# A change to a kernel

A Trainium2 kernel in raw Bass. Each change is traced through the code before it is run; then its result is given, and at the end why.

## The inputs

From the reference program:

~~~python
D_MODEL = 2048
BATCH = 1
SEQ = 256
DEPTH = 1
CHUNK = 64
EPS = 1e-6
POOL_WIDTH = 1024
POOL_WINDOWS = (2, 4, 8, 16)
N_POOL_GROUPS = 4
POOL_GROUP = POOL_WIDTH // N_POOL_GROUPS
N_Q_HEADS = 16
N_KV_HEADS = 4
HEAD_DIM = 64
ATTN_WIDTH = N_Q_HEADS * HEAD_DIM
KV_WIDTH = N_KV_HEADS * HEAD_DIM
WINDOW = 128
WINDOW_CHUNKS = WINDOW // CHUNK
CONV_WIDTH = 1024
CONV_KERNEL = 31
N_BRANCHES = 3
IN_SPLITS = (POOL_WIDTH, POOL_WIDTH, ATTN_WIDTH, KV_WIDTH, KV_WIDTH, ATTN_WIDTH,
             CONV_WIDTH, CONV_WIDTH, CONV_WIDTH, N_BRANCHES * D_MODEL)
IN_WIDTH = 2 * POOL_WIDTH + 2 * ATTN_WIDTH + 2 * KV_WIDTH + 3 * CONV_WIDTH + N_BRANCHES * D_MODEL
kernel_name = "hybrid_pool_swa_conformer_parallel"
_drawn_inputs = setup_inputs
def setup_inputs(seed: int = 0) -> dict:
    key = jax.random.key(seed)
    ks = jax.random.split(key, 20)
    f32 = jnp.float32
    def nrm(k, shape, scale):
        return jax.random.normal(k, shape, f32) * scale
    L, D = DEPTH, D_MODEL
    return {
        "x": nrm(ks[0], (BATCH, SEQ, D), 1.0),
        "c": nrm(ks[1], (BATCH, D), 1.0),
        "norm_g": 1.0 + nrm(ks[2], (L, D), 0.05),
        "w_ada": nrm(ks[3], (L, D, 3 * D), 0.5 * D ** -0.5),
        "b_ada": nrm(ks[4], (L, 3 * D), 0.01),
        "w_in": nrm(ks[5], (L, D, IN_WIDTH), D ** -0.5),
        "pool_w": nrm(ks[6], (L, N_POOL_GROUPS, POOL_GROUP, POOL_GROUP), POOL_GROUP ** -0.5),
        "pool_scale": 1.0 + nrm(ks[7], (L, POOL_WIDTH), 0.1),
        "attn_sink": nrm(ks[8], (L, N_Q_HEADS), 1.0),
        "conv_dw": nrm(ks[9], (L, CONV_KERNEL, CONV_WIDTH), CONV_KERNEL ** -0.5),
        "conv_dw_b": nrm(ks[10], (L, CONV_WIDTH), 0.01),
        "conv_ln_g": 1.0 + nrm(ks[11], (L, CONV_WIDTH), 0.05),
        "conv_ln_b": nrm(ks[12], (L, CONV_WIDTH), 0.01),
        "conv_pw": nrm(ks[13], (L, CONV_WIDTH, CONV_WIDTH), CONV_WIDTH ** -0.5),
        "w_branch_pool": nrm(ks[14], (L, POOL_WIDTH, D), POOL_WIDTH ** -0.5),
        "w_branch_attn": nrm(ks[15], (L, ATTN_WIDTH, D), ATTN_WIDTH ** -0.5),
        "w_branch_conv": nrm(ks[16], (L, CONV_WIDTH, D), CONV_WIDTH ** -0.5),
        "w_out": nrm(ks[17], (L, D, D), D ** -0.5),
        "final_g": 1.0 + nrm(ks[18], (D,), 0.05),
    }
def setup_inputs(seed=0):
    import zlib
    import numpy as np
    out = dict(_drawn_inputs(seed))
    spreads = {}
    factors = {'norm_g': 6.072,
     'b_ada': 8.0,
     'pool_scale': 5.814,
     'attn_sink': 8.0,
     'conv_dw_b': 64.0,
     'conv_ln_g': 49.522,
     'conv_ln_b': 200.0}
    for name, (base, spread) in spreads.items():
        noise = np.random.default_rng([zlib.crc32(name.encode()), seed]).standard_normal(out[name].shape)
        drawn = base * np.exp(spread * noise) if base else spread * noise
        out[name] = __import__('jax').numpy.asarray(drawn.astype(out[name].dtype))
    for name, factor in factors.items():
        out[name] = (out[name] * factor).astype(out[name].dtype)
    return out
~~~

## The kernel

This version passes the check below. Parts that the changes do not touch are left out, as marked.

~~~python
import concourse.bass as bass
from concourse import mybir
from contextlib import ExitStack
P = 128
D_MODEL, SEQ = 2048, 256
TH = SEQ // P
KT = D_MODEL // P
COLS = 512
PK = 4
RING = 4
EPS = 1e-6
BRANCH = 1024
BT = BRANCH // P
TAPS = 31
HEADS, KV_HEADS, HEAD_DIM = 16, 4, 64
GROUP = HEADS // KV_HEADS
CHUNK = 64
WINDOWS = (2, 4, 8, 16)
PAD = 16
SLOT = TAPS - 1 + SEQ
COL_POOL_U, COL_POOL_Z, COL_Q, COL_KV, COL_ATTN_Z = 0, 1024, 2048, 3072, 3584
COL_CONV_A, COL_CONV_B, COL_CONV_Z, COL_GATES = 4608, 5632, 6656, 7680
MASKED = -1e30
V_NORM_G, V_B_ADA, V_POOL_SCALE, V_DW_B, V_LN_G, V_LN_B, V_ROWS = 0, 16, 64, 72, 80, 88, 96
CHUNKS = [("a0", 4), ("b0", 4), ("a1", 4), ("b1", 4), ("u0", 4), ("u1", 4), ("zp0", 4), ("zp1", 4),
# ... lines 26 to 30 left out
OPEN = ("a0", "b0", "a1", "b1", "u0", "u1", "zp0")
QUARTERS = 4
WIDTH = len(OPEN)
OPENING = WIDTH * QUARTERS
STAY = 2
NUM, CHUNK_OF, END = {}, {}, {}
_m, _n = 0, 0
for _name, _pieces in CHUNKS:
    for _i in range(_pieces):
# ... lines 40 to 44 left out
        NUM[_name] = _n
        _n += 1
M_END = _m
LOADS = []
for _i in range(4):
    LOADS += [("shift", 0, _i), ("scale", 0, _i)]
for _k in range(QUARTERS):
    for _j in range(WIDTH):
        LOADS += [("weights", WIDTH * _k + _j, 0)]
        if _k + 1 < QUARTERS and 2 <= _j < 6:
            LOADS += [("shift", _k + 1, _j - 2), ("scale", _k + 1, _j - 2)]
GATE_AFTER = (112, 113, 115, 116, 118, 119, 121, 122, 124, 125, 127, 128, 130, 131, 133, 134)
# ... lines 57 to 60 left out
LOAD_OF = {load: g for g, load in enumerate(LOADS)}
RAWS = 6
SLOT_OF, BEFORE = [], []
# ... lines 64 to 69 left out
def load_of(m):
    return LOAD_OF["weights", m, 0]
def landed(g):
    return 16 * sum(s == SLOT_OF[g] for s in SLOT_OF[:g + 1])
def shifts(g):
    return sum(load[0] == "shift" for load in LOADS[:g + 1])
def raws(g):
    return g + 1 - shifts(g)
TAPS_AT = {m: 4 for m in range(26, 88)}
QUAD = 32
def program(nc, a, out):
    F32 = mybir.dt.float32
    F32R = mybir.dt.float32r
    ALU = mybir.AluOpType
    ACT = mybir.ActivationFunctionType
    AX = mybir.AxisListType.X
    HALF = D_MODEL // 2
    base = 16512
    KB = 1024
    def at(name, shape, dt, offset):
        return nc.alloc_sbuf_tensor_at(name, shape, dt, offset=base + offset)
    act_h = at("act_h", [P, KT, SEQ], F32R, 0)
    act_l = at("act_l", [P, KT, SEQ], F32R, 16 * KB)
    wh = at("wh", [P, RING, PK, COLS], F32R, 32 * KB)
    wl = at("wl", [P, RING, PK, COLS], F32R, 64 * KB)
    raw = [at(f"raw{s}", [P, PK, COLS], F32, offset * KB) for s, offset in enumerate((96, 104, 112, 120, 128, 184))]
    square_out = at("square_out", [P, D_MODEL], F32, 144 * KB)
    h_tmp = at("h_tmp", [P, PK, SEQ], F32, 136 * KB)
    x_chan = at("x_chan", [P, KT, SEQ], F32, 144 * KB)
    x_tok = at("x_tok", [P, TH, D_MODEL], F32, 160 * KB)
    ada_sums = at("ada_sums", [P, COLS], F32, 176 * KB)
    shift_rows = at("shift_rows", [P, COLS], F32, 178 * KB)
# ... lines 102 to 138 left out
    ident = at("ident", [P, P], F32, 200 * KB)
    ones = at("ones", [P, P], F32, 200 * KB + 512)
    vec = at("vec", [P, V_ROWS], F32, 201 * KB)
# ... lines 142 to 145 left out
    small = at("small", [P, 128], F32, 201 * KB + 6016)
# ... lines 147 to 153 left out
    mod_scale = small[:, 52:56]
    mod_shift = small[:, 56:60]
# ... lines 156 to 162 left out
    out_sum = small[:, 90:92]
    x_var = small[:, 92:94]
    newton = small[:, 94:96]
    pick = small[:, 96:97]
    ctx = ExitStack()
    with ctx:
        def bank(name, shape):
            return ctx.enter_context(nc.psum_tensor(name, shape, F32))
        def sem(name):
            return ctx.enter_context(nc.semaphore(name))
        acc = [bank("acc_even", [P, TH, COLS]), bank("acc_odd", [P, TH, COLS])]
        pa = bank("side_a", [P, 2 * COLS])
        pb = bank("side_b", [P, 2 * COLS])
        pa_tok = pa[:, :].rearrange("p (h c) -> p h c", h=TH)
        pb_tok = pb[:, :].rearrange("p (h c) -> p h c", h=TH)
        x_loaded, vec_loaded, tap_loaded = sem("x_loaded"), sem("vec_loaded"), sem("tap_loaded")
        c_loaded, sink_loaded, pool_w_loaded = sem("c_loaded"), sem("sink_loaded"), sem("pool_w_loaded")
        gate_b_loaded, x_res_loaded, final_loaded = sem("gate_b_loaded"), sem("x_res_loaded"), sem("final_loaded")
        stored = sem("stored")
        loaded = [sem(f"loaded_{s}") for s in range(RAWS)]
        high_done = sem("high_done")
        raw_done = sem("raw_done")
        shift_done = sem("shift_done")
        used = sem("used")
        acc_free = [sem("acc_even_free"), sem("acc_odd_free")]
        pool_chain, dve_chain = sem("pool_chain"), sem("dve_chain")
        ident_ready, consts_ready, pads_ready = sem("ident_ready"), sem("consts_ready"), sem("pads_ready")
        counts_ready = sem("counts_ready")
        vec_t, vec_ready, c_ready = sem("vec_transposed"), sem("vec_ready"), sem("c_ready")
        c_spread, pick_ready = sem("c_spread"), sem("pick_ready")
        part_copied, part_added, part_done = sem("part_copied"), sem("part_added"), sem("part_done")
        part_silu = sem("part_silu")
        var_ready, root_ready = sem("var_ready"), sem("root_ready")
        x_squared, x_scaled = sem("x_squared"), sem("x_scaled")
        x_t, x_copied = sem("x_transposed"), sem("x_copied")
        shift_copied = sem("shift_copied")
        mod_t, mod_ready = sem("mod_transposed"), sem("mod_ready")
        h_full, h_high, h_ready = sem("h_full"), sem("h_high"), sem("h_ready")
# ... lines 201 to 226 left out
        x_rows = a["x"][0].rearrange("(h p) n -> p h n", p=P)
        out_rows = out[0].rearrange("(h p) n -> p h n", p=P)
        SOURCE = {"a0": (w_in, COL_CONV_A), "a1": (w_in, COL_CONV_A + COLS), "b0": (w_in, COL_CONV_B),
# ... lines 230 to 242 left out
        def freed(name):
            return acc_free[NUM[name] % 2], NUM[name] // 2 + 1
        def sums_of(name):
            return acc[NUM[name] % 2] if name in NUM else pa_tok
        PARTS = WIDTH - STAY
        part_banks = [pa[:, 0:COLS], pa[:, COLS:2 * COLS], pb[:, COLS:2 * COLS]]
        def part_turn(m, h):
            return 2 * (PARTS * (m // WIDTH) + m % WIDTH - STAY) + h
        def x_side(b):
            return acc[b % 2][:, :, :].rearrange("p h (t s) -> p (h t) s", s=SEQ)
        UNITS = 2 * KV_HEADS
        PAIRS = GROUP // 2
        def unit_pair(u):
            return u // 4
        def unit_heads(u):
            for n in range(GROUP):
                j = n // PAIRS
                yield n, j, 2 * unit_pair(u) + j, PAIRS * (u // 2 % 2) + n % PAIRS
        def score_step(u):
            return 71 + 2 * u
        @block.sync
        def _(sp):
            sp.dma_start(c_in, a["c"][0].rearrange("(p k) -> p k", k=KT)).then_inc(c_loaded, 16)
            sp.dma_start(x_tok[:, :, :], x_rows).then_inc(x_loaded, 16)
            for g, (kind, q, i) in enumerate(LOADS):
                before = BEFORE[g]
                if before >= 0 and LOADS[before][0] == "shift":
                    sp.wait_ge(shift_done, shifts(before))
                elif before >= 0:
                    sp.wait_ge(raw_done, raws(before))
                if kind == "weights":
                    name, piece, _ = CHUNK_OF[q]
                    w, col = SOURCE[name]
                    k0 = PK * piece
                else:
                    w, k0 = w_ada, PK * i
                    col = COLS * q + {"shift": 0, "scale": D_MODEL, "gate": 2 * D_MODEL}[kind]
                sp.dma_start(raw[SLOT_OF[g]][:, :, :], w[:, k0:k0 + PK, col:col + COLS]).then_inc(loaded[SLOT_OF[g]], 16)
            for h in range(TH):
                sp.wait_ge(out_ready, h + 1)
                sp.dma_start(out_rows[:, h, 0:HALF], x_res[:, h, 0:HALF]).then_inc(stored, 16)
            sp.wait_ge(stored, 16 * 2 * TH)
        @block.gpsimd
        def _(pool):
            count = [0]
            def chained(ins):
                count[0] += 1
                ins.then_inc(pool_chain, 1)
                pool.wait_ge(pool_chain, count[0])
            chained(nc.gpsimd.memset(ident[:, :], 0.0))
            nc.gpsimd.affine_select(out=ident[:, :], in_=ident[:, :], compare_op=ALU.not_equal, fill=1.0,
                                    base=0, pattern=[[-1, P]], channel_multiplier=1).then_inc(ident_ready, 1)
            for row, name, rows in ((V_NORM_G, "norm_g", 16), (V_B_ADA, "b_ada", 48),
                                    (V_POOL_SCALE, "pool_scale", 8), (V_DW_B, "conv_dw_b", 8),
                                    (V_LN_G, "conv_ln_g", 8), (V_LN_B, "conv_ln_b", 8)):
                pool.dma_start(vec_rows[row:row + rows, :], a[name][0].rearrange("(r p) -> r p", p=P)
                               ).then_inc(vec_loaded, 16)
            tap_view = a["conv_dw"][0].rearrange("k (t c) -> (k t) c", c=P)
            for i in range(2):
                pool.dma_start(tap_rows[0:124, i, :], tap_view[124 * i:124 * (i + 1), :]).then_inc(tap_loaded, 16)
            pool.dma_start(sinks, a["attn_sink"][0, :].partition_broadcast(P)).then_inc(sink_loaded, 16)
            nc.gpsimd.iota(inv_count[:, 3, :], pattern=[[1, PAD]], base=1, channel_multiplier=0,
                           allow_small_or_imprecise_dtypes=True).then_inc(counts_ready, 1)
            nc.gpsimd.memset(ones[:, :], 1.0)
            chained(nc.gpsimd.memset(mask[:, :], 0.0))
            nc.gpsimd.memset(mask[0:CHUNK, CHUNK:P], MASKED)
            nc.gpsimd.memset(mask[0:CHUNK, P + 3 * CHUNK:P + 4 * CHUNK], MASKED)
            nc.gpsimd.memset(mask[CHUNK:P, P:P + CHUNK], MASKED).then_inc(consts_ready, 1)
            pool.wait_ge(x_t, 4)
            pool.dma_start(pool_w[:, :, :, :], a["pool_w"][0].rearrange("g (k p) n -> p g k n", p=P)
                           ).then_inc(pool_w_loaded, 16)
            pool.wait_ge(h_ready, 4)
            nc.gpsimd.memset(conv_slots[:, 2:BT + 2, 0:TAPS - 1], 0.0)
            nc.gpsimd.memset(pool_in[:, :, 0:PAD], 0.0).then_inc(pads_ready, 1)
            pool.wait_ge(used, END["pw1"])
            pool.dma_start(x_res[:, :, :], x_rows).then_inc(x_res_loaded, 16)
            pool.dma_start(final_rows[:, :], a["final_g"].partition_broadcast(P)).then_inc(final_loaded, 16)
            pool.wait_ge(y_t, 6)
            pool.dma_start(gate_rows[:, :], a["b_ada"][0, 2 * D_MODEL:3 * D_MODEL].partition_broadcast(P)
                           ).then_inc(gate_b_loaded, 16)
        @block.scalar
        def _(act):
            def split(m):
                if m < M_END:
                    g = load_of(m)
                    act.wait_ge(loaded[SLOT_OF[g]], landed(g))
                    if m >= RING:
                        act.wait_ge(used, m - RING + 1)
                    nc.scalar.activation(wh[:, m % RING], raw[SLOT_OF[g]][:, :, :], ACT.Copy).then_inc(high_done, 1)
            def evacuate(name, dst, func):
                act.wait_ge(used, END[name])
                nc.scalar.activation(dst, sums_of(name)[:, :, :], func).then_inc(acc_free[NUM[name] % 2], 1)
            def spread(dst, src, ready, count, signal):
                act.wait_ge(ready, count)
                nc.scalar.activation(dst, src, ACT.Copy).then_inc(signal, 1)
            def by_tiles(bank_):
                return bank_[:, :].rearrange("p (t s) -> p t s", t=4)
            act.wait_ge(c_loaded, 16)
            nc.scalar.activation(c_act, c_in, ACT.Silu).then_inc(c_ready, 1)
            act.wait_ge(x_loaded, 16)
            for h in range(TH):
                if h:
                    act.wait_ge(x_squared, h)
                nc.scalar.activation(square_out[:, :], x_tok[:, h, :], ACT.Square,
                                     accum_out=x_sum[:, h:h + 1]).then_inc(x_squared, 1)
# ... lines 348 to 350 left out
                spread(x_chan[:, 4 * b:4 * b + 4, :], x_side(b), x_t, b + 1, x_copied)
            def copy_shift(q):
                spread(shift_rows[:, :], pb[:, 0:COLS], shift_done, 4 * (q + 1), shift_copied)
            def modulate(q):
                act.wait_ge(mod_ready, q + 1)
                if q:
                    act.wait_ge(h_ready, q)
                for t in range(PK):
                    last = nc.scalar.activation(h_tmp[:, t, :], x_chan[:, PK * q + t, :], ACT.Identity,
                                                scale=mod_scale[:, t:t + 1], bias=mod_shift[:, t:t + 1])
                last.then_inc(h_full, 1)
                act.wait_ge(h_full, q + 1)
                nc.scalar.activation(act_h[:, PK * q:PK * q + PK, :], h_tmp[:, :, :], ACT.Copy).then_inc(h_high, 1)
            def keep(m):
                act.wait_ge(used, m + 1)
                for h in range(TH):
                    nc.scalar.activation(part[CHUNK_OF[m][0]][:, h, :], part_banks[part_turn(m, h) % 3], ACT.Copy
                                         ).then_inc(part_copied, 1)
            copy_shift(0)
            split(0)
            modulate(0)
            for k in range(QUARTERS - 1):
                m = WIDTH * k
                split(m + 1)
# ... lines 375 to 391 left out
            def softmax_exp(u):
                width = P * (u % 2 + 1)
                act.wait_ge(max_ready, u + 1)
                for g in range(GROUP):
                    cols = slice(g * width, (g + 1) * width)
                    nc.scalar.activation(probs[:, cols], probs[:, cols], ACT.Exp, bias=neg_max[:, g:g + 1],
                                         accum_out=denom[:, g:g + 1])
                nc.scalar.activation(sink_exp, sink_exp, ACT.Exp).then_inc(exp_done, 1)
            def copy_probs(u):
                width = COLS * (u % 2 + 1)
                act.wait_ge(probs_td, u + 1)
                nc.scalar.activation(probs_t[:, :, :].rearrange("p k c -> p (k c)")[:, 0:width],
                                     pb[:, 0:width], ACT.Copy).then_inc(probs_copied, 1)
            def take_q(i):
                name = f"q{i}"
                act.wait_ge(used, END[name])
                for h in range(TH):
                    last = nc.scalar.activation(
                        q_tok[:, h, :].rearrange("p (g k d) -> p k g d", k=2, g=GROUP),
                        sums_of(name)[:, h, :].rearrange("p (k g d) -> p k g d", k=2, g=GROUP), ACT.Copy)
                last.then_inc(acc_free[NUM[name] % 2], 1)
            def gate_sigmoid(name, buffer, merges):
                if merges:
                    act.wait_ge(merged_ready, merges)
                evacuate(name, gate_sig[buffer][:, :, :], ACT.Sigmoid)
            def square_result(j, h, ready):
                act.wait_ge(res_ready, ready)
                if j or h:
                    act.wait_ge(res_squared, TH * j + h)
                nc.scalar.activation(square_dump, x_res[:, h, bass.ts(j, COLS)], ACT.Square,
                                     accum_out=out_sums[:, 4 * h + j:4 * h + j + 1]).then_inc(res_squared, 1)
# ... lines 423 to 526 left out
        def _(dve):
            count = [0]
            def chained(ins):
                count[0] += 1
                ins.then_inc(dve_chain, 1)
                dve.wait_ge(dve_chain, count[0])
            def split(m):
                if m < M_END:
                    dve.wait_ge(high_done, m + 1)
                    nc.vector.tensor_tensor(wl[:, m % RING], raw[SLOT_OF[load_of(m)]][:, :, :],
                                            wh[:, m % RING].bitcast(F32), ALU.subtract).then_inc(raw_done, 1)
            def low_halves(number, dst_h, dst_l, src):
                dve.wait_ge(y_high, number)
                nc.vector.tensor_tensor(dst_l, src[:, :].rearrange("p (t s) -> p t s", t=4),
                                        dst_h.bitcast(F32), ALU.subtract).then_inc(y_ready, 1)
            def inverse_root(root, var, tmp, number):
                dve.wait_ge(root_ready, number)
                chained(nc.vector.reciprocal(root, root))
                chained(nc.vector.scalar_tensor_tensor(tmp, root, -0.5, root, ALU.mult, ALU.mult))
                chained(nc.vector.tensor_tensor(tmp, tmp, var, ALU.mult))
                chained(nc.vector.scalar_tensor_tensor(root, tmp, 1.5, root, ALU.add, ALU.mult))
            def vectors():
                dve.wait_ge(vec_t, 1)
                nc.vector.tensor_copy(vec[:, :], pa[:, 0:V_ROWS])
                nc.vector.tensor_copy(taps[:, :].rearrange("p (i r) -> p i r", i=2),
                                      pa[:, 128:640].rearrange("p (i r) -> p i r", i=2)[:, :, 0:124]
                                      ).then_inc(vec_ready, 1)
                dve.wait_ge(vec_ready, 1)
                scale_b = vec[:, V_B_ADA + KT:V_B_ADA + 2 * KT]
                chained(nc.vector.tensor_scalar(scale_b, scale_b, 1.0, None, ALU.add))
            def scale_piece(q, i):
                g = LOAD_OF["scale", q, i]
                if q and i == 0:
                    dve.wait_ge(mod_t, q)
                dve.wait_ge(loaded[SLOT_OF[g]], landed(g))
                if i:
                    dve.wait_ge(raw_done, raws(LOAD_OF["scale", q, i - 1]))
                for t in range(PK):
                    src, column = raw[SLOT_OF[g]][:, t, :], c_act[:, PK * i + t:PK * i + t + 1]
                    if i == 0 and t == 0:
                        last = nc.vector.tensor_scalar(ada_sums[:, :], src, column, None, ALU.mult)
                    else:
                        last = nc.vector.scalar_tensor_tensor(ada_sums[:, :], src, column, ada_sums[:, :],
                                                              ALU.mult, ALU.add)
                    if t < PK - 1:
                        chained(last)
                last.then_inc(raw_done, 1)
            def modulation_columns(q):
                k = PK * q
                dve.wait_ge(mod_t, q + 1)
                if q:
                    dve.wait_ge(h_high, q)
                chained(nc.vector.tensor_tensor(mod_scale, pb[:, PK:2 * PK], vec[:, V_B_ADA + KT + k:V_B_ADA + KT + k + 4],
                                                ALU.add))
                nc.vector.tensor_tensor(mod_shift, pb[:, 0:PK], vec[:, V_B_ADA + k:V_B_ADA + k + 4], ALU.add)
                nc.vector.tensor_tensor(mod_scale, mod_scale, vec[:, V_NORM_G + k:V_NORM_G + k + 4], ALU.mult
                                        ).then_inc(mod_ready, 1)
            def hidden_low(q):
                dve.wait_ge(h_high, q + 1)
                nc.vector.tensor_tensor(act_l[:, PK * q:PK * q + PK, :], h_tmp[:, :, :],
                                        act_h[:, PK * q:PK * q + PK, :].bitcast(F32), ALU.subtract).then_inc(h_ready, 1)
            def add_part(m):
                total = part[CHUNK_OF[m][0]]
                dve.wait_ge(used, m + 1)
                dve.wait_ge(part_copied, 2 * PARTS)
                for h in range(TH):
                    nc.vector.tensor_tensor(total[:, h, :], part_banks[part_turn(m, h) % 3], total[:, h, :], ALU.add
                                            ).then_inc(part_added, 1)
            def last_part(name):
                total = part[name][:, :, :]
                dve.wait_ge(used, END[name])
                dve.wait_ge(part_added, 4 * PARTS)
                ins = nc.vector.tensor_tensor(total, sums_of(name)[:, :, :], total, ALU.add)
                if name in NUM:
                    ins.then_inc(acc_free[NUM[name] % 2], 1)
                    dve.wait_ge(*freed(name))
                    nc.vector.engine_nop().then_inc(part_done, 1)
                else:
                    ins.then_inc(part_done, 1)
            dve.wait_ge(c_ready, 1)
            nc.vector.tensor_copy(c_wide[:, :, :], c_act.unsqueeze(2).broadcast_to([P, KT, QUAD])).then_inc(c_spread, 1)
            dve.wait_ge(ident_ready, 1)
            nc.vector.tensor_reduce(pick, ident[:, :].rearrange("p (a b) -> p b a", b=QUAD)[:, 0:1, :], AX, ALU.add
                                    ).then_inc(pick_ready, 1)
            scale_piece(0, 0)
            dve.wait_ge(x_squared, 2)
            nc.vector.tensor_scalar(x_var, x_sum, 1.0 / D_MODEL, EPS, ALU.mult, ALU.add).then_inc(var_ready, 1)
            dve.wait_ge(var_ready, 1)
            inverse_root(x_rstd, x_var, newton, 1)
            for h in range(TH):
                last = nc.vector.tensor_scalar(x_tok[:, h, :], x_tok[:, h, :], x_rstd[:, h:h + 1], None, ALU.mult)
            last.then_inc(x_scaled, 1)
            scale_piece(0, 1)
            vectors()
            scale_piece(0, 2)
            dve.wait_ge(counts_ready, 1)
            for g in range(4):
                chained(nc.vector.tensor_scalar(inv_count[:, g, :], inv_count[:, 3, :], float(WINDOWS[g]), None, ALU.min))
            chained(nc.vector.reciprocal(inv_count[:, :, :], inv_count[:, :, :]))
            scale_piece(0, 3)
            modulation_columns(0)
            split(0)
            hidden_low(0)
            for k in range(QUARTERS - 1):
                m = WIDTH * k
                split(m + 1)
# ... lines 633 to 694 left out
            def pool_gated(i):
                half = zs_pool[:, :, bass.ts(i, COLS)]
                dve.wait_ge(pool_mm, i + 1)
                if i:
                    dve.wait_ge(*freed("zp1"))
                else:
                    dve.wait_ge(part_silu, 2)
                nc.vector.tensor_tensor(half, (pb_tok, pa_tok)[i], pool_silu[i][:, :, :], ALU.mult
                                        ).then_inc(pool_z_used, 1)
# ... lines 704 to 726 left out
            def denominators(u):
                dve.wait_ge(exp_done, u + 1)
                chained(nc.vector.tensor_tensor(denom, denom, sink_exp, ALU.add))
                nc.vector.reciprocal(inv_den, denom).then_inc(denom_ready, 1)
            def attend(u):
                h = u % 2
                dve.wait_ge(pv_done, u + 1)
                dve.wait_ge(denom_ready, u + 1)
                dve.wait_ge(*freed(f"za{unit_pair(u)}"))
                for n, _, hkv, g in unit_heads(u):
                    z = zs_attn[:, h, bass.ts(hkv * GROUP + g, HEAD_DIM)]
                    last = nc.vector.scalar_tensor_tensor(z, pb[:, bass.ts(n, HEAD_DIM)], inv_den[:, n:n + 1], z,
                                                          ALU.mult, ALU.mult)
                last.then_inc(attn_ready, 1)
# ... lines 741 to 773 left out
            def residual(j):
                name, cols = f"o{j}", bass.ts(j, COLS)
                dve.wait_ge(used, END[name])
                if j:
                    dve.wait_ge(res_ready, j)
                nc.vector.tensor_tensor(out_tmp[:, :, :], sums_of(name)[:, :, :],
                                        gate_rows[:, cols].unsqueeze(1).broadcast_to([P, TH, COLS]), ALU.mult
                                        ).then_inc(acc_free[NUM[name] % 2], 1)
                dve.wait_ge(*freed(name))
                nc.vector.tensor_tensor(x_res[:, :, cols], x_res[:, :, cols], out_tmp[:, :, :], ALU.add
                                        ).then_inc(res_ready, 1)
            def scale_result(j):
                cols = bass.ts(j, COLS)
                if j == 0:
                    dve.wait_ge(final_loaded, 16)
                dve.wait_ge(res_squared, TH * (j + 1))
                nc.vector.tensor_tensor(x_res[:, :, cols], x_res[:, :, cols],
                                        final_rows[:, cols].unsqueeze(1).broadcast_to([P, TH, COLS]), ALU.mult)
# ... lines 792 to 911 left out
        def _(pe):
            def products(lhs_h, lhs_l, k, slot, i, sums, h, begin, end):
                tokens = slice(P * h, P * (h + 1))
                xh, xl = lhs_h[:, k, tokens], lhs_l[:, k, tokens]
                nc.tensor.matmul(sums, xh, wh[:, slot, i, :], start=begin, stop=False)
                nc.tensor.matmul(sums, xh, wl[:, slot, i, :], start=False, stop=False)
                return nc.tensor.matmul(sums, xl, wh[:, slot, i, :], start=False, stop=end)
            def piece(lhs_h, lhs_l, k0, m, sums, first, last):
                pe.wait_ge(raw_done, raws(load_of(m)))
                for i in range(PK):
                    for h in range(TH):
                        ins = products(lhs_h, lhs_l, k0 + i, m % RING, i, sums[:, h, :], h,
                                       first and i == 0, last and i == PK - 1)
                ins.then_inc(used, 1)
            def transpose4(dst, src, ready):
                for t in range(4):
                    for h in range(TH):
                        ins = nc.tensor.transpose(dst[:, SEQ * t + P * h:SEQ * t + P * (h + 1)],
                                                  src(h, t), ident[:, :])
                ins.then_inc(ready, 1)
            def block_of(buf, col=0):
                return lambda h, t: buf[:, h, col + P * t:col + P * (t + 1)]
            def shift_piece(q, i):
                g = LOAD_OF["shift", q, i]
                pe.wait_ge(loaded[SLOT_OF[g]], landed(g))
                if q and i == 0:
                    pe.wait_ge(mod_ready, q)
                for t in range(PK):
                    rows = slice(QUAD * t, QUAD * (t + 1))
                    ins = nc.tensor.matmul(pb[rows, 0:COLS], c_wide[:, PK * i + t, :], raw[SLOT_OF[g]][:, t, :],
                                           start=(i == 0), stop=(i == 3), tile_position=(0, QUAD * t))
                ins.then_inc(shift_done, 1)
            def modulation(q):
                pe.wait_ge(shift_copied, q + 1)
                pe.wait_ge(pick_ready, 1)
                for t in range(PK):
                    nc.tensor.matmul(pb[:, t:t + 1], shift_rows[:, P * t:P * (t + 1)], pick, start=True, stop=True)
                pe.wait_ge(raw_done, raws(LOAD_OF["scale", q, 3]))
                pe.wait_ge(consts_ready, 1)
                for t in range(PK):
                    ins = nc.tensor.matmul(pb[:, PK + t:PK + t + 1], ada_sums[:, P * t:P * (t + 1)], ones[:, 0:1],
                                           start=True, stop=True)
                ins.then_inc(mod_t, 1)
            def halves(m):
                pe.wait_ge(raw_done, raws(load_of(m)))
                for h in range(TH):
                    turn = part_turn(m, h)
                    if 3 <= turn < 3 + 2 * PARTS:
                        pe.wait_ge(part_copied, turn - 2)
                    elif turn >= 3:
                        pe.wait_ge(part_added, turn - 2 - 2 * PARTS)
                    for i in range(PK):
                        ins = products(act_h, act_l, PK * (m // WIDTH) + i, m % RING, i, part_banks[turn % 3], h,
                                       i == 0, i == PK - 1)
                ins.then_inc(used, 1)
            pe.wait_ge(c_spread, 1)
            shift_piece(0, 0)
            shift_piece(0, 1)
            pe.wait_ge(ident_ready, 1)
            pe.wait_ge(x_scaled, 1)
            for b in range(4):
                if b >= 2:
                    pe.wait_ge(x_copied, b - 1)
                dst = x_side(b)
                for t in range(4):
                    for h in range(TH):
                        ins = nc.tensor.transpose(dst[:, t, P * h:P * (h + 1)],
                                                  x_tok[:, h, COLS * b + P * t:COLS * b + P * (t + 1)], ident[:, :])
                ins.then_inc(x_t, 1)
            pe.wait_ge(vec_loaded, 16 * 6)
            pe.wait_ge(tap_loaded, 16 * 2)
            nc.tensor.transpose(pa[:, 0:V_ROWS], vec_rows[0:V_ROWS, :], ident[0:V_ROWS, 0:V_ROWS])
            nc.tensor.transpose(pa[:, 128:252], tap_rows[0:124, 0, :], ident[0:124, 0:124])
            nc.tensor.transpose(pa[:, 384:508], tap_rows[0:124, 1, :], ident[0:124, 0:124]).then_inc(vec_t, 1)
            shift_piece(0, 2)
            shift_piece(0, 3)
            modulation(0)
            pe.wait_ge(x_copied, 4)
            pe.wait_ge(vec_ready, 1)
            for k in range(QUARTERS - 1):
                pe.wait_ge(h_ready, k + 1)
                for j in range(WIDTH):
                    m = WIDTH * k + j
                    if j < STAY:
                        piece(act_h, act_l, PK * k, m, sums_of(OPEN[j]), k == 0, False)
                    else:
                        halves(m)
                    if 1 <= j < 5:
                        shift_piece(k + 1, j - 1)
                    if j == 5:
                        modulation(k + 1)
            pe.wait_ge(h_ready, QUARTERS)
            def pool_mix(i):
                pe.wait_ge(mixed_ready, i + 1)
                pe.wait_ge(pool_w_loaded, 16)
                pe.wait_ge(u_copied, i + 1)
                dst = (pb, pa)[i]
                for h in range(TH):
                    for gg in range(2):
                        g = 2 * i + gg
                        for k in range(2):
                            lo = PAD + P * h
                            ins = nc.tensor.matmul(dst[:, COLS * h + SEQ * gg:COLS * h + SEQ * (gg + 1)],
                                                   pool_in[:, 2 * g + k, lo:lo + P], pool_w[:, g, k, :],
                                                   start=(k == 0), stop=(k == 1))
                ins.then_inc(pool_mm, 1)
            def unit_scores(u):
                h = u % 2
                width = P * (h + 1)
                if u:
                    pe.wait_ge(scores_read, u)
                pe.wait_ge(q_copied, 1 + min(u, 1))
                pe.wait_ge(k_copied, 1)
                for n, j, hkv, g in sorted(unit_heads(u), key=lambda head: (head[3], head[1])):
                    rows = slice(HEAD_DIM * j, HEAD_DIM * (j + 1))
                    ins = nc.tensor.matmul(pa[:, SEQ * n:SEQ * n + width], q_chan[rows, unit_pair(u), g, P * h:P * (h + 1)],
                                           k_chan[rows, unit_pair(u), 0:width], start=True, stop=True)
                ins.then_inc(scores_done, 1)
            def unit_transpose(u):
                h = u % 2
                width = P * (h + 1)
                pe.wait_ge(exp_done, u + 1)
                if u:
                    pe.wait_ge(attn_ready, u)
                for kt in range(h + 1):
                    for g in range(GROUP):
                        ins = nc.tensor.transpose(pb[:, COLS * kt + P * g:COLS * kt + P * (g + 1)],
                                                  probs[:, g * width + P * kt:g * width + P * (kt + 1)], ident[:, :])
                ins.then_inc(probs_td, 1)
            def unit_values(u):
                h = u % 2
                pe.wait_ge(probs_copied, u + 1)
                for n, _, hkv, _ in unit_heads(u):
                    for kt in range(h + 1):
                        ins = nc.tensor.matmul(pb[:, HEAD_DIM * n:HEAD_DIM * (n + 1)],
                                               probs_t[:, kt, P * n:P * (n + 1)],
                                               kv_tok[:, kt, SEQ + HEAD_DIM * hkv:SEQ + HEAD_DIM * (hkv + 1)],
                                               start=(kt == 0), stop=(kt == h))
                ins.then_inc(pv_done, 1)
            def column_sums(dst, ready):
                nc.tensor.matmul(dst, ones[:, :], ln_stat[:, :], start=True, stop=True).then_inc(ready, 1)
# ... lines 1053 to 1169 left out
_INPUTS = ["x", "c", "norm_g", "w_ada", "b_ada", "w_in", "pool_w", "pool_scale", "attn_sink", "conv_dw",
           "conv_dw_b", "conv_ln_g", "conv_ln_b", "conv_pw", "w_branch_pool", "w_branch_attn",
           "w_branch_conv", "w_out", "final_g"]
def kernel(**inputs):
# ... lines 1174 to 1178 left out
    for name in _INPUTS:
        array = np.ascontiguousarray(inputs[name])
        arrays[f"in_{name}"] = array
        args[name] = nc.dram_tensor(f"in_{name}", array.shape, mybir.dt.from_np(array.dtype),
                                    kind="ExternalInput").ap()
    out = nc.dram_tensor("out", (1, SEQ, D_MODEL), mybir.dt.float32, kind="ExternalOutput").ap()
# ... lines 1185 to 1188 left out
~~~

## The check

Each version is built for the chip and then run in the instruction-level simulator with its race detector on. The run must end, and the outputs must be finite and agree with the reference within bounds. A version can fail by a data race, a semaphore race, a deadlock, NaN or inf, wrong values, a read of memory that it has not written, or a refusal by the build. The simulator fills memory that was never written with NaN and refuses most reads of bytes that still belong to an earlier tile.

## Change 1, to the kernel above

~~~diff
--- before.py
+++ after.py
@@ -45,9 +45,7 @@
         NUM[_name] = _n
         _n += 1
 M_END = _m
-LOADS = []
-for _i in range(4):
-    LOADS += [("shift", 0, _i), ("scale", 0, _i)]
+LOADS = [(_kind, 0, _i) for _kind in ("scale", "shift") for _i in range(4)]
 for _k in range(QUARTERS):
     for _j in range(WIDTH):
         LOADS += [("weights", WIDTH * _k + _j, 0)]
@@ -163,7 +161,6 @@
     out_sum = small[:, 90:92]
     x_var = small[:, 92:94]
     newton = small[:, 94:96]
-    pick = small[:, 96:97]
     ctx = ExitStack()
     with ctx:
         def bank(name, shape):
@@ -189,7 +186,8 @@
         ident_ready, consts_ready, pads_ready = sem("ident_ready"), sem("consts_ready"), sem("pads_ready")
         counts_ready = sem("counts_ready")
         vec_t, vec_ready, c_ready = sem("vec_transposed"), sem("vec_ready"), sem("c_ready")
-        c_spread, pick_ready = sem("c_spread"), sem("pick_ready")
+        c_spread = sem("c_spread")
+        first_loaded, first_high, first_low = sem("first_half_loaded"), sem("first_half_high"), sem("first_half_low")
         part_copied, part_added, part_done = sem("part_copied"), sem("part_added"), sem("part_done")
         part_silu = sem("part_silu")
         var_ready, root_ready = sem("var_ready"), sem("root_ready")
@@ -248,6 +246,8 @@
         part_banks = [pa[:, 0:COLS], pa[:, COLS:2 * COLS], pb[:, COLS:2 * COLS]]
         def part_turn(m, h):
             return 2 * (PARTS * (m // WIDTH) + m % WIDTH - STAY) + h
+        def scale_columns(q):
+            return pb[:, 1:1 + PK] if q else pb[:, COLS:COLS + PK]
         def x_side(b):
             return acc[b % 2][:, :, :].rearrange("p h (t s) -> p (h t) s", s=SEQ)
         UNITS = 2 * KV_HEADS
@@ -263,8 +263,10 @@
         @block.sync
         def _(sp):
             sp.dma_start(c_in, a["c"][0].rearrange("(p k) -> p k", k=KT)).then_inc(c_loaded, 16)
-            sp.dma_start(x_tok[:, :, :], x_rows).then_inc(x_loaded, 16)
             for g, (kind, q, i) in enumerate(LOADS):
+                if g == 1:
+                    for h in range(TH):
+                        sp.dma_start(x_tok[:, h, :], x_rows[:, h, :]).then_inc(x_loaded, 16)
                 before = BEFORE[g]
                 if before >= 0 and LOADS[before][0] == "shift":
                     sp.wait_ge(shift_done, shifts(before))
@@ -277,7 +279,13 @@
                 else:
                     w, k0 = w_ada, PK * i
                     col = COLS * q + {"shift": 0, "scale": D_MODEL, "gate": 2 * D_MODEL}[kind]
-                sp.dma_start(raw[SLOT_OF[g]][:, :, :], w[:, k0:k0 + PK, col:col + COLS]).then_inc(loaded[SLOT_OF[g]], 16)
+                first = 0
+                if g == load_of(0):
+                    first = PK // 2
+                    sp.dma_start(raw[SLOT_OF[g]][:, 0:first, :], w[:, k0:k0 + first, col:col + COLS]
+                                 ).then_inc(first_loaded, 16)
+                sp.dma_start(raw[SLOT_OF[g]][:, first:PK, :], w[:, k0 + first:k0 + PK, col:col + COLS]
+                             ).then_inc(loaded[SLOT_OF[g]], 16)
             for h in range(TH):
                 sp.wait_ge(out_ready, h + 1)
                 sp.dma_start(out_rows[:, h, 0:HALF], x_res[:, h, 0:HALF]).then_inc(stored, 16)
@@ -311,7 +319,7 @@
             pool.wait_ge(x_t, 4)
             pool.dma_start(pool_w[:, :, :, :], a["pool_w"][0].rearrange("g (k p) n -> p g k n", p=P)
                            ).then_inc(pool_w_loaded, 16)
-            pool.wait_ge(h_ready, 4)
+            pool.wait_ge(h_ready, KT)
             nc.gpsimd.memset(conv_slots[:, 2:BT + 2, 0:TAPS - 1], 0.0)
             nc.gpsimd.memset(pool_in[:, :, 0:PAD], 0.0).then_inc(pads_ready, 1)
             pool.wait_ge(used, END["pw1"])
@@ -339,8 +347,8 @@
                 return bank_[:, :].rearrange("p (t s) -> p t s", t=4)
             act.wait_ge(c_loaded, 16)
             nc.scalar.activation(c_act, c_in, ACT.Silu).then_inc(c_ready, 1)
-            act.wait_ge(x_loaded, 16)
             for h in range(TH):
+                act.wait_ge(x_loaded, 16 * (h + 1))
                 if h:
                     act.wait_ge(x_squared, h)
                 nc.scalar.activation(square_out[:, :], x_tok[:, h, :], ACT.Square,
@@ -351,24 +359,40 @@
                 spread(x_chan[:, 4 * b:4 * b + 4, :], x_side(b), x_t, b + 1, x_copied)
             def copy_shift(q):
                 spread(shift_rows[:, :], pb[:, 0:COLS], shift_done, 4 * (q + 1), shift_copied)
+            def first_split(half):
+                g = load_of(0)
+                tiles = slice(PK // 2 * half, PK // 2 * (half + 1))
+                if half:
+                    act.wait_ge(loaded[SLOT_OF[g]], landed(g))
+                else:
+                    act.wait_ge(first_loaded, 16)
+                nc.scalar.activation(wh[:, 0, tiles, :], raw[SLOT_OF[g]][:, tiles, :], ACT.Copy
+                                     ).then_inc(high_done if half else first_high, 1)
+            def modulate_tile(t):
+                act.wait_ge(mod_ready, 1)
+                nc.scalar.activation(act_h[:, t, :], x_chan[:, t, :], ACT.Identity, scale=mod_scale[:, t:t + 1],
+                                     bias=mod_shift[:, t:t + 1]).then_inc(h_high, 1)
             def modulate(q):
                 act.wait_ge(mod_ready, q + 1)
-                if q:
-                    act.wait_ge(h_ready, q)
+                act.wait_ge(h_ready, PK * q)
                 for t in range(PK):
                     last = nc.scalar.activation(h_tmp[:, t, :], x_chan[:, PK * q + t, :], ACT.Identity,
                                                 scale=mod_scale[:, t:t + 1], bias=mod_shift[:, t:t + 1])
                 last.then_inc(h_full, 1)
-                act.wait_ge(h_full, q + 1)
-                nc.scalar.activation(act_h[:, PK * q:PK * q + PK, :], h_tmp[:, :, :], ACT.Copy).then_inc(h_high, 1)
+                act.wait_ge(h_full, q)
+                nc.scalar.activation(act_h[:, PK * q:PK * q + PK, :], h_tmp[:, :, :], ACT.Copy).then_inc(h_high, PK)
             def keep(m):
                 act.wait_ge(used, m + 1)
                 for h in range(TH):
                     nc.scalar.activation(part[CHUNK_OF[m][0]][:, h, :], part_banks[part_turn(m, h) % 3], ACT.Copy
                                          ).then_inc(part_copied, 1)
             copy_shift(0)
-            split(0)
-            modulate(0)
+            first_split(0)
+            modulate_tile(0)
+            modulate_tile(1)
+            first_split(1)
+            modulate_tile(2)
+            modulate_tile(3)
             for k in range(QUARTERS - 1):
                 m = WIDTH * k
                 split(m + 1)
@@ -571,20 +595,35 @@
                     if t < PK - 1:
                         chained(last)
                 last.then_inc(raw_done, 1)
+            def first_split(half):
+                g = load_of(0)
+                tiles = slice(PK // 2 * half, PK // 2 * (half + 1))
+                dve.wait_ge(high_done if half else first_high, 1)
+                nc.vector.tensor_tensor(wl[:, 0, tiles, :], raw[SLOT_OF[g]][:, tiles, :],
+                                        wh[:, 0, tiles, :].bitcast(F32), ALU.subtract
+                                        ).then_inc(raw_done if half else first_low, 1)
             def modulation_columns(q):
                 k = PK * q
                 dve.wait_ge(mod_t, q + 1)
                 if q:
-                    dve.wait_ge(h_high, q)
-                chained(nc.vector.tensor_tensor(mod_scale, pb[:, PK:2 * PK], vec[:, V_B_ADA + KT + k:V_B_ADA + KT + k + 4],
+                    dve.wait_ge(h_high, PK * q)
+                chained(nc.vector.tensor_tensor(mod_scale, scale_columns(q), vec[:, V_B_ADA + KT + k:V_B_ADA + KT + k + 4],
                                                 ALU.add))
-                nc.vector.tensor_tensor(mod_shift, pb[:, 0:PK], vec[:, V_B_ADA + k:V_B_ADA + k + 4], ALU.add)
-                nc.vector.tensor_tensor(mod_scale, mod_scale, vec[:, V_NORM_G + k:V_NORM_G + k + 4], ALU.mult
+                nc.vector.tensor_tensor(mod_scale, mod_scale, vec[:, V_NORM_G + k:V_NORM_G + k + 4], ALU.mult)
+                groups = pb[:, 0:COLS].rearrange("p (t g r) -> p t g r", t=PK, g=PK)[:, :, :, 0]
+                chained(nc.vector.tensor_reduce(mod_shift, groups, AX, ALU.add))
+                nc.vector.tensor_tensor(mod_shift, mod_shift, vec[:, V_B_ADA + k:V_B_ADA + k + 4], ALU.add
                                         ).then_inc(mod_ready, 1)
+            def hidden_tile(t):
+                chained(nc.vector.tensor_scalar(h_tmp[:, t, :], x_chan[:, t, :], mod_scale[:, t:t + 1],
+                                                mod_shift[:, t:t + 1], ALU.mult, ALU.add))
+                dve.wait_ge(h_high, t + 1)
+                nc.vector.tensor_tensor(act_l[:, t, :], h_tmp[:, t, :], act_h[:, t, :].bitcast(F32), ALU.subtract
+                                        ).then_inc(h_ready, 1)
             def hidden_low(q):
-                dve.wait_ge(h_high, q + 1)
+                dve.wait_ge(h_high, PK * (q + 1))
                 nc.vector.tensor_tensor(act_l[:, PK * q:PK * q + PK, :], h_tmp[:, :, :],
-                                        act_h[:, PK * q:PK * q + PK, :].bitcast(F32), ALU.subtract).then_inc(h_ready, 1)
+                                        act_h[:, PK * q:PK * q + PK, :].bitcast(F32), ALU.subtract).then_inc(h_ready, PK)
             def add_part(m):
                 total = part[CHUNK_OF[m][0]]
                 dve.wait_ge(used, m + 1)
@@ -605,9 +644,6 @@
                     ins.then_inc(part_done, 1)
             dve.wait_ge(c_ready, 1)
             nc.vector.tensor_copy(c_wide[:, :, :], c_act.unsqueeze(2).broadcast_to([P, KT, QUAD])).then_inc(c_spread, 1)
-            dve.wait_ge(ident_ready, 1)
-            nc.vector.tensor_reduce(pick, ident[:, :].rearrange("p (a b) -> p b a", b=QUAD)[:, 0:1, :], AX, ALU.add
-                                    ).then_inc(pick_ready, 1)
             scale_piece(0, 0)
             dve.wait_ge(x_squared, 2)
             nc.vector.tensor_scalar(x_var, x_sum, 1.0 / D_MODEL, EPS, ALU.mult, ALU.add).then_inc(var_ready, 1)
@@ -617,16 +653,20 @@
                 last = nc.vector.tensor_scalar(x_tok[:, h, :], x_tok[:, h, :], x_rstd[:, h:h + 1], None, ALU.mult)
             last.then_inc(x_scaled, 1)
             scale_piece(0, 1)
+            scale_piece(0, 2)
+            scale_piece(0, 3)
             vectors()
-            scale_piece(0, 2)
+            modulation_columns(0)
+            hidden_tile(0)
+            first_split(0)
+            hidden_tile(1)
+            first_split(1)
+            hidden_tile(2)
+            hidden_tile(3)
             dve.wait_ge(counts_ready, 1)
             for g in range(4):
                 chained(nc.vector.tensor_scalar(inv_count[:, g, :], inv_count[:, 3, :], float(WINDOWS[g]), None, ALU.min))
             chained(nc.vector.reciprocal(inv_count[:, :, :], inv_count[:, :, :]))
-            scale_piece(0, 3)
-            modulation_columns(0)
-            split(0)
-            hidden_low(0)
             for k in range(QUARTERS - 1):
                 m = WIDTH * k
                 split(m + 1)
@@ -923,6 +963,16 @@
                         ins = products(lhs_h, lhs_l, k0 + i, m % RING, i, sums[:, h, :], h,
                                        first and i == 0, last and i == PK - 1)
                 ins.then_inc(used, 1)
+            def first_piece(sums):
+                for i in range(PK):
+                    pe.wait_ge(h_ready, i + 1)
+                    if i == 0:
+                        pe.wait_ge(first_low, 1)
+                    if i == PK // 2:
+                        pe.wait_ge(raw_done, raws(load_of(0)))
+                    for h in range(TH):
+                        ins = products(act_h, act_l, i, 0, i, sums[:, h, :], h, i == 0, False)
+                ins.then_inc(used, 1)
             def transpose4(dst, src, ready):
                 for t in range(4):
                     for h in range(TH):
@@ -941,16 +991,19 @@
                     ins = nc.tensor.matmul(pb[rows, 0:COLS], c_wide[:, PK * i + t, :], raw[SLOT_OF[g]][:, t, :],
                                            start=(i == 0), stop=(i == 3), tile_position=(0, QUAD * t))
                 ins.then_inc(shift_done, 1)
-            def modulation(q):
-                pe.wait_ge(shift_copied, q + 1)
-                pe.wait_ge(pick_ready, 1)
-                for t in range(PK):
-                    nc.tensor.matmul(pb[:, t:t + 1], shift_rows[:, P * t:P * (t + 1)], pick, start=True, stop=True)
+            def scale_sums(q):
                 pe.wait_ge(raw_done, raws(LOAD_OF["scale", q, 3]))
                 pe.wait_ge(consts_ready, 1)
                 for t in range(PK):
-                    ins = nc.tensor.matmul(pb[:, PK + t:PK + t + 1], ada_sums[:, P * t:P * (t + 1)], ones[:, 0:1],
+                    ins = nc.tensor.matmul(scale_columns(q)[:, t:t + 1], ada_sums[:, P * t:P * (t + 1)], ones[:, 0:1],
                                            start=True, stop=True)
+                return ins
+            def modulation(q):
+                pe.wait_ge(shift_copied, q + 1)
+                for t in range(PK):
+                    ins = nc.tensor.transpose(pb[:, P * t:P * (t + 1)], shift_rows[:, P * t:P * (t + 1)], ident[:, :])
+                if q:
+                    ins = scale_sums(q)
                 ins.then_inc(mod_t, 1)
             def halves(m):
                 pe.wait_ge(raw_done, raws(load_of(m)))
@@ -964,12 +1017,7 @@
                         ins = products(act_h, act_l, PK * (m // WIDTH) + i, m % RING, i, part_banks[turn % 3], h,
                                        i == 0, i == PK - 1)
                 ins.then_inc(used, 1)
-            pe.wait_ge(c_spread, 1)
-            shift_piece(0, 0)
-            shift_piece(0, 1)
-            pe.wait_ge(ident_ready, 1)
-            pe.wait_ge(x_scaled, 1)
-            for b in range(4):
+            def x_transposes(b):
                 if b >= 2:
                     pe.wait_ge(x_copied, b - 1)
                 dst = x_side(b)
@@ -978,21 +1026,34 @@
                         ins = nc.tensor.transpose(dst[:, t, P * h:P * (h + 1)],
                                                   x_tok[:, h, COLS * b + P * t:COLS * b + P * (t + 1)], ident[:, :])
                 ins.then_inc(x_t, 1)
+            pe.wait_ge(ident_ready, 1)
+            pe.wait_ge(x_scaled, 1)
+            pe.wait_ge(c_spread, 1)
+            x_transposes(0)
+            x_transposes(1)
+            shift_piece(0, 0)
+            x_transposes(2)
+            shift_piece(0, 1)
+            x_transposes(3)
             pe.wait_ge(vec_loaded, 16 * 6)
             pe.wait_ge(tap_loaded, 16 * 2)
             nc.tensor.transpose(pa[:, 0:V_ROWS], vec_rows[0:V_ROWS, :], ident[0:V_ROWS, 0:V_ROWS])
             nc.tensor.transpose(pa[:, 128:252], tap_rows[0:124, 0, :], ident[0:124, 0:124])
             nc.tensor.transpose(pa[:, 384:508], tap_rows[0:124, 1, :], ident[0:124, 0:124]).then_inc(vec_t, 1)
             shift_piece(0, 2)
+            scale_sums(0)
             shift_piece(0, 3)
             modulation(0)
             pe.wait_ge(x_copied, 4)
             pe.wait_ge(vec_ready, 1)
             for k in range(QUARTERS - 1):
-                pe.wait_ge(h_ready, k + 1)
+                if k:
+                    pe.wait_ge(h_ready, PK * (k + 1))
                 for j in range(WIDTH):
                     m = WIDTH * k + j
-                    if j < STAY:
+                    if m == 0:
+                        first_piece(sums_of(OPEN[0]))
+                    elif j < STAY:
                         piece(act_h, act_l, PK * k, m, sums_of(OPEN[j]), k == 0, False)
                     else:
                         halves(m)
@@ -1000,7 +1061,7 @@
                         shift_piece(k + 1, j - 1)
                     if j == 5:
                         modulation(k + 1)
-            pe.wait_ge(h_ready, QUARTERS)
+            pe.wait_ge(h_ready, KT)
             def pool_mix(i):
                 pe.wait_ge(mixed_ready, i + 1)
                 pe.wait_ge(pool_w_loaded, 16)
~~~

### Trace

1. Hunks in diff order.
- `LOADS` opens with four scale loads and then four shift loads. Touches `raw` slots and the `shifts`/`raws` numbers.
- `pick` and `pick_ready` go. `first_loaded`, `first_high`, `first_low` arrive.
- `scale_columns(q)`: `pb[:, 512:516]` for q=0, else `pb[:, 1:5]`.
- SP: `x_tok` loaded by two DMAs after load 0, both on `x_loaded`. Weight load 0 is cut into two DMAs.
- Pool: `h_ready` threshold 4 becomes `KT`=16.
- ACT: `x_loaded` waited per h; `first_split`, `modulate_tile`; `modulate` counts in `PK`.
- DVE: `first_split`, new `modulation_columns`, `hidden_tile`, `h_ready` by `PK`, start order altered.
- PE: `first_piece`, `scale_sums`, transposes in `modulation`, start order altered, `h_ready` thresholds.

2. Load numbering. g=0..3 are scale, g=4..7 shift, g=8 is weights 0. `raws(3)`=4, `raws(8)`=9-4=5. DVE increments `raw_done` four times in `scale_piece(0, 0..3)`, then once in `first_split(1)`, giving 5. `piece(…, 1, …)` wants `raws(load_of(1))`=6, from `split(1)`. The counts agree. How `SLOT_OF` and `BEFORE` are filled is in lines left out. `first_low` is separate, so the half split does not disturb `raw_done`.

3. Weight load 0. The slot wait stands before both DMAs. The first half increments `first_loaded`, waited at 16; the second increments `loaded[SLOT_OF[8]]`, waited at `landed(8)`. Each semaphore names its own bytes, tiles 0:2 and 2:4. ACT writes `wh[:, 0, 0:2]`, DVE waits `first_high`, PE waits `first_low`. For i=2 PE waits `raws(8)`=5. Covered.

4. `x_tok`. SP issues `x_tok[:, 0, :]` and `x_tok[:, 1, :]` back to back, each `.then_inc(x_loaded, 16)`. ACT for h=0 has `act.wait_ge(x_loaded, 16 * (h + 1))`, so 16 while both are in flight. Can the second DMA's increments help meet 16? The Trainium skill's DMA page says that a DMA's engines post their +1s independently and that two DMAs in flight on one semaphore can let the first wait pass before its data has landed. So 16 can be met by a mixture, with ACT squaring a half that is not complete. This is a possible fault; whether it shows depends on how completions arrive. h=1 waits 32, the full sum, and is sound.

5. Start order, checked for a cycle. PE: `ident_ready`, `x_scaled`, `c_spread`, transposes 0 and 1, `shift_piece(0,0)`, transposes 2 (wants `x_copied` 1), shift 1, transposes 3 (wants 2), vec transposes, shift 2, `scale_sums(0)` (wants `raw_done` 4), shift 3, `modulation(0)` (wants `shift_copied` 1). DVE: scale 0, x scaling, scale 1, 2, 3, `vectors()` (wants `vec_t`), then `modulation_columns(0)` (wants `mod_t`). ACT copies four `x_side` blocks, then `copy_shift(0)` at `shift_done` 4. Of the shift loads g=4..7, g=6 and g=7 reuse slots freed by scales that come earlier on each consumer. No engine waits on something behind itself.

6. PSUM columns. For q=0 `scale_sums` writes `pb[:, 512:516]`, another bank than the open shift accumulation in `pb[:, 0:512]`. The next writer of that bank is `halves(2)`, turn 2. PE reaches it after `h_ready` waits in `first_piece`, and the DVE read of the scale columns precedes those. For q=1 the transposes fill `pb[:, 0:512]`, and four matmuls overwrite columns 1..4. `groups` reads columns 128t+32g: 0, 32, 64, 96, 128, … None lies in 1..4.

7. Values of the reduce. Transposed column r holds partition r of `shift_rows`, and each 32-row quadrant repeats one partial sum. Taking r=0 of each quadrant and adding four gives the shift, as `pick` did. Input [P,4,4] over its last axis gives [P,4], the shape of `mod_shift`. One PSUM input is legal for VectorE.

8. DVE read of `x_chan` in `hidden_tile(t)`, t=0..3: written by ACT's block 0. DVE has no direct wait on `x_copied`, but PE waited for `x_copied` 2 before transposes 3, and `mod_t` comes after that. DVE waits `mod_t` 1. Ordered.

9. DVE reads of `mod_scale` and `mod_shift` in `hidden_tile(0)`. Neighbours on DVE are:
- unchained multiply into `mod_scale`;
- `chained(nc.vector.tensor_reduce(mod_shift, groups, AX, ALU.add))`;
- `nc.vector.tensor_tensor(mod_shift, mod_shift, vec[…], ALU.add).then_inc(mod_ready, 1)`;
- `chained(nc.vector.tensor_scalar(h_tmp[:, t, :], x_chan[:, t, :], mod_scale[…], mod_shift[:, t:t + 1], …))`.

Is there a wait between the third and fourth? `modulation_columns` ends at the increment. `hidden_tile` begins with `tensor_scalar`; its `dve.wait_ge(h_high, t + 1)` follows that instruction. Only ACT waits `mod_ready`, in `modulate_tile`. The chain wait before the third covers the multiply on a FIFO engine, but not the third itself.

10. Does queue order close it? The Trainium skill's VectorE page states that the drain does not make a same-engine read-after-write safe, and names exactly a [P,1] statistic used as the next operation's per-partition scalar. Both operands start in quadrant 0, so nothing is held for a quadrant change. The kernel itself inserts a wait everywhere else: `dve.wait_ge(vec_ready, 1)` inside `vectors()`, `dve.wait_ge(var_ready, 1)`, `chained` throughout `inverse_root`. Here the write of `mod_shift` and its read as pointer scalar are unordered on every schedule. That stands as a data race. Tiles 1..3 are covered later by the chain waits.

11. Remaining counts. `h_high`: four single increments, then `PK` per quarter; `modulation_columns(1)` waits 4. `h_ready`: 4, 8, 12, 16; `modulate(1)` waits 4, and PE for k=1 waits 8. `h_full` is first incremented in `modulate(1)` to 1, which waits 1. `high_done` is 1 after `first_split(1)`, then `split(1)` waits 2. WAR on `h_tmp` by `modulate(1)` is closed by `h_ready` 4. Later readers of `h_ready`, if any, lie in lines left out.

12. Weighing. Two faults stand: the partial wait on the shared `x_loaded`, earlier but dependent on mixed completions, and the missing wait between `mod_shift` and `hidden_tile(0)`, which no schedule orders. The second is the more certain, and a race detector should report it as a data race on `mod_shift` in SBUF. A semaphore race on `x_loaded` is the next likeliest report.

Verdict before the run: it fails with a data race (chance of passing: 10 in 100).

### Result

The version failed with a semaphore race.

~~~text
SemaphoreRace: Activation (I-558) waits for semaphore $100 x_loaded >= 16, which can be met by SP (I-119) (incremented it to 16) and also by SP (I-120) (incremented it to 32): on hardware the wait may pass after either.
~~~

## Trying a fix

Step 4 found this: Activation I-558 is the `x_loaded` wait for 16, and SP I-119 and I-120 are the two `x_tok` DMAs. Each half needs its own semaphore. Step 9's missing DVE wait on `mod_ready` before `hidden_tile(0)` is mended too.

~~~diff
--- before.py
+++ after.py
@@ -174,4 +174,5 @@
         pb_tok = pb[:, :].rearrange("p (h c) -> p h c", h=TH)
         x_loaded, vec_loaded, tap_loaded = sem("x_loaded"), sem("vec_loaded"), sem("tap_loaded")
+        x_half_loaded = [x_loaded, sem("x_second_half_loaded")]
         c_loaded, sink_loaded, pool_w_loaded = sem("c_loaded"), sem("sink_loaded"), sem("pool_w_loaded")
         gate_b_loaded, x_res_loaded, final_loaded = sem("gate_b_loaded"), sem("x_res_loaded"), sem("final_loaded")
@@ -267,5 +268,5 @@
                 if g == 1:
                     for h in range(TH):
-                        sp.dma_start(x_tok[:, h, :], x_rows[:, h, :]).then_inc(x_loaded, 16)
+                        sp.dma_start(x_tok[:, h, :], x_rows[:, h, :]).then_inc(x_half_loaded[h], 16)
                 before = BEFORE[g]
                 if before >= 0 and LOADS[before][0] == "shift":
@@ -349,5 +350,5 @@
             nc.scalar.activation(c_act, c_in, ACT.Silu).then_inc(c_ready, 1)
             for h in range(TH):
-                act.wait_ge(x_loaded, 16 * (h + 1))
+                act.wait_ge(x_half_loaded[h], 16)
                 if h:
                     act.wait_ge(x_squared, h)
@@ -616,4 +617,5 @@
                                         ).then_inc(mod_ready, 1)
             def hidden_tile(t):
+                dve.wait_ge(mod_ready, 1)
                 chained(nc.vector.tensor_scalar(h_tmp[:, t, :], x_chan[:, t, :], mod_scale[:, t:t + 1],
                                                 mod_shift[:, t:t + 1], ALU.mult, ALU.add))
~~~

Each half of `x_tok` now has a semaphore that only its own DMA raises, so 16 means that half has landed. The DVE wait on `mod_ready` orders the write of `mod_shift` before its read as a scalar; the increment precedes it on the same engine, so it cannot block. One more semaphore is allocated. The remaining risk is a hidden fault, likely a left-out reader of `h_ready` or `h_high` that still counts in the old units. Chance of passing: 83 in 100.

The patched version passed the check.

The run confirms that the patched version passes, though it was not run on a chip. The patch cures the `x_loaded` fault and keeps the two DMAs and their overlap. The `mod_ready` hunk had no run of its own, so that run does not prove it was needed. Its wait decides only for tile 0, and is met already for tiles 1 to 3. The forecast's risk in left-out readers was a guess; no such fault showed.

## Why change 1 failed

An increment that a wait did not count is safe if it is ordered after the wait, or after the increments that the wait counted. The second half's increment was ordered after neither. The Trainium skill's DMA page gives the reason: the engines of two DMAs in flight post independently. A chip could sum stale bytes of `x_tok[:, 0, :]` into `x_sum`; this was not run on a chip. Before the change, one DMA filled `x_tok`, and the wait asked for its whole count.

The trace in hindsight. Step 4 found the cause, including the mixture of completions. Its "whether it shows depends on how completions arrive" is true of values on a chip, but not of the check's report. Step 12 then went wrong: it ranked this as "dependent on mixed completions" below the `mod_shift` fault. The ambiguity is fixed by the code, two unordered increments of 16 against a wait for 16, so the check can report it without an unlucky schedule. It is also met earlier: ACT waits on `x_loaded` before DVE can reach `x_scaled`, and `hidden_tile(0)` comes after that.

The second fault, steps 9 and 10, stands in the printed code of the failing version. The patched version does not have it, since `dve.wait_ge(mod_ready, 1)` was added. The failing run stopped earlier, so no run shows what the detector would say of it; the VectorE page supports harm there.

Step 5's "ACT copies four `x_side` blocks" rests on a loop line that is left out. Its sentence on the slots of loads `g=4..7` rests on the left-out lines that fill `SLOT_OF` and `BEFORE`. Step 6 is wrong that turn 2 belongs to `halves(2)`: `part_turn` gives turns 0 and 1 to m=2, so turn 2 is the first half of `halves(3)`. The order it argues still holds, since PE reaches that after `first_piece`. Step 9 is wrong that only ACT waits `mod_ready`, in `modulate_tile`: ACT's `modulate` and PE's `shift_piece` wait on it too. DVE does not, so the missing wait stands.

To carry over. When one DMA is split into two that share a semaphore, check whether any wait asks for less than the sum of both; if so, and the second's increments are ordered neither after that wait nor after the first's, the wait names neither transfer. Rank such a fault by where its wait is reached, not by how likely the bad timing seems.
